# A change to a kernel

A Trainium2 kernel in Tile for eight cores. Each change is traced through the code before it is run; then its result is given, and at the end why.

## The inputs

From the reference program:

~~~python
D_MODEL = 1024
BATCH = 1
SEQ = 512
DEPTH = 2
GRID_W = 64
GLA_HEADS = 4
GLA_DK = 64
GLA_DV = 128
GLA_RANK = 16
GLA_TAU = 16.0
GLA_CHUNK = 64
NA_HEADS = 8
NA_DH = 64
WIN_H = 8
WIN_W = 16
Q_BLOCK_W = 16
K_BLOCK_W = 32
N_EXPERTS = 32
N_GROUPS = 4
EXPERTS_PER_GROUP = N_EXPERTS // N_GROUPS
TOP_K = 2
D_EXPERT = 512
MOE_BLOCK = 128
GLA_QK_W = GLA_HEADS * GLA_DK
GLA_V_W = GLA_HEADS * GLA_DV
NA_W = NA_HEADS * NA_DH
MIX_W = GLA_V_W + NA_W
IN_W = 2 * GLA_QK_W + 2 * GLA_V_W + 2 * GLA_RANK + 3 * NA_W
EPS = 1e-6
NEG = -1e30
kernel_name = "hybrid_gla_natten_grouped_moe_encoder"
_drawn_inputs = setup_float32
def setup_float32(seed: int = 0) -> dict:
    key = jax.random.key(0)
    ks = jax.random.split(key, 20)
    nrm = lambda k, s: jax.random.normal(k, s, jnp.float32)
    D = D_MODEL
    return {
        "x": nrm(ks[0], (BATCH, SEQ, D)),
        "c": nrm(ks[1], (BATCH, D)),
        "w_ada": nrm(ks[2], (DEPTH, D, 6 * D)) * (0.5 * D ** -0.5),
        "b_ada": nrm(ks[3], (DEPTH, 6 * D)) * 0.02,
        "attn_norm": 1.0 + 0.05 * nrm(ks[4], (DEPTH, D)),
        "ffn_norm": 1.0 + 0.05 * nrm(ks[5], (DEPTH, D)),
        "w_in": nrm(ks[6], (DEPTH, D, IN_W)) * D ** -0.5,
        "gla_gate_w": nrm(ks[7], (DEPTH, 2, GLA_RANK, GLA_QK_W)) * GLA_RANK ** -0.5,
        "gla_gate_b": 0.1 * nrm(ks[8], (DEPTH, 2, GLA_QK_W)),
        "gla_out_norm": 1.0 + 0.05 * nrm(ks[9], (DEPTH, GLA_DV)),
        "na_q_norm": 1.0 + 0.05 * nrm(ks[10], (DEPTH, NA_DH)),
        "na_k_norm": 1.0 + 0.05 * nrm(ks[11], (DEPTH, NA_DH)),
        "na_rpb": 0.02 * nrm(ks[12], (DEPTH, NA_HEADS, 2 * WIN_H - 1, 2 * WIN_W - 1)),
        "w_out": nrm(ks[13], (DEPTH, MIX_W, D)) * MIX_W ** -0.5,
        "router_w": nrm(ks[14], (D, N_EXPERTS)) * D ** -0.5,
        "router_b": 0.01 * nrm(ks[15], (N_EXPERTS,)),
        "w1": nrm(ks[16], (DEPTH, N_EXPERTS, D, D_EXPERT)) * D ** -0.5,
        "w3": nrm(ks[17], (DEPTH, N_EXPERTS, D, D_EXPERT)) * D ** -0.5,
        "w2": nrm(ks[18], (DEPTH, N_EXPERTS, D_EXPERT, D)) * D_EXPERT ** -0.5,
    }
def setup_float32(seed=0):
    import zlib
    import numpy as np
    out = dict(_drawn_inputs(seed))
    spreads = {}
    factors = {'na_q_norm': 8.0, 'na_k_norm': 4.388, 'na_rpb': 8.0}
    for name, (base, spread) in spreads.items():
        noise = np.random.default_rng([zlib.crc32(name.encode()), seed]).standard_normal(out[name].shape)
        drawn = base * np.exp(spread * noise) if base else spread * noise
        out[name] = __import__('jax').numpy.asarray(drawn.astype(out[name].dtype))
    for name, factor in factors.items():
        out[name] = (out[name] * factor).astype(out[name].dtype)
    return out
def setup_inputs():
    return {k: jnp.asarray(v).astype(jnp.bfloat16) for k, v in setup_float32(0).items()}
~~~

## The kernel

This version passes the check below. Parts that the changes do not touch are left out, as marked.

~~~python
import numpy as np
import ml_dtypes
import concourse.bass as bass
from concourse import mybir
F32 = mybir.dt.float32
BF = mybir.dt.bfloat16
U16 = mybir.dt.uint16
FP = mybir.dt.float16
ACTF = mybir.ActivationFunctionType
ALU = mybir.AluOpType
AX = mybir.AxisListType
RG = [list(range(8))]
C = 64
I32 = mybir.dt.int32
EPS = 1e-6
NEG = -1e30
BLK = [0, 8, 24, 32]
def input_shard_spec():
    eight = ("core_a", "core_b", "hbm")
    return {
        "gla_gate_w": (None, None, None, ("core_a", "core_b")),
        "gla_gate_b": (None, None, ("core_a", "core_b")),
        "na_rpb": (None, eight, None, None),
        "w1": (None, eight, None, None),
        "w3": (None, eight, None, None),
        "w2": (None, eight, None, None),
    }
def _consts():
    t = np.arange(128)
    a, b = t[:, None], t[None, :]
    cols = {}
    cols["ident"] = (a == b)
    cols["anti"] = (a + b == 127)
    cols["trif"] = ((a <= b).astype(np.float32) - (a <= 63)) / 16
    cols["trib"] = ((a >= b).astype(np.float32) - (a >= 64)) / 16
    cols["ef"] = (a > b) / 16
    cols["eb"] = (a < b) / 16
    cols["scf"] = np.stack([np.ones(128), t <= 63], 1) / 16
    cols["scb"] = np.stack([np.ones(128), t >= 64], 1) / 16
    same = (a // 64) == (b // 64)
    cols["bd64"] = same / 64
    cols["bones"] = same
    cols["btri"] = same & (a < b)
    cols["ones"] = np.ones((128, 128))
    cols["mkb"] = a > b
    cols["iota"] = np.broadcast_to(np.arange(1, 2 * C + 1)[None], (128, 2 * C))
    cols["thr"] = np.broadcast_to(64 * np.arange(7)[None], (128, 7))
    cols["i04"] = np.broadcast_to(np.arange(4)[None], (128, 4))
    m = np.zeros((128, 3, 8, 32), np.float32)
    for ty, n in enumerate([0, 1, 3]):
        q = 16 * n + np.arange(16)
        cs = np.clip(q - 8, 0, 48)
        kc = BLK[n] + np.arange(32)
        ok = (kc[None] >= cs[:, None]) & (kc[None] < cs[:, None] + 16)
        mm = np.where(ok, 0.0, NEG)
        for p in range(128):
            m[127 - p, ty] = mm[8 * (p // 64) + p % 8][None]
    cols_nam = m.reshape(128, 768)
    off, arrs, o = {}, [], 0
    for k, v in cols.items():
        v = np.asarray(v, np.float32)
        off[k] = (o, o + v.shape[1])
        o += v.shape[1]
        arrs.append(v)
    nam = np.asarray(cols_nam, np.float32).astype(ml_dtypes.bfloat16)
    return np.concatenate(arrs, 1).astype(ml_dtypes.bfloat16), off, nam
DUMP = None
def kernel(tc, ins, outs):
    nc = tc.nc
    pid = nc.sync.partition_id()
    pe, act, dve, pool, sp = nc.tensor, nc.scalar, nc.vector, nc.gpsimd, nc.sync
    from contextlib import ExitStack
    st = ExitStack()
    with st:
        EN = mybir.EngineType
# ... lines 76 to 81 left out
        def T(shape, dt=F32, tag=None, bufs=None, name=None):
            return sb.tile(list(shape), dt, tag=tag or name, name=name or tag, bufs=bufs)
        def PS(name="b", dt=F32):
            return ps.tile([128, 512 if dt == F32 else 1024], dt, tag="b", name=name)
        def dump(nm, ap):
            if DUMP is not None and nm in DUMP:
                dd = nc.dram_tensor("d_" + nm, list(ap.shape), ap.dtype)
                sp.dma_start(out=dd[tuple(slice(None) for _ in ap.shape)], in_=ap)
        def mm(out, lhsT, rhs, start, stop, **kw):
            return pe.matmul(out, lhsT, rhs, start=start, stop=stop, skip_group_check=True, **kw)
        wmz = T([128, 128], BF, name="wmz")
        dve.memset(wmz[:], 0.0)
        wps = pw.tile([128, 512], F32, name="wps")
        def warm(n):
            for _ in range(n):
                mm(wps[:].rearrange("p (a c) -> p a c", a=4), wmz[:], wmz[:].unsqueeze(1).to_broadcast([128, 4, 128]), True, True)
        carr, coff, namarr = _consts()
        cdram = nc.inline_tensor(carr, name="kconsts")
        namd = nc.inline_tensor(namarr, name="knam")
        cst = T([128, carr.shape[1]], BF, name="cst")
        bcol = T([128, 96], F32, name="bcol")
        def CC(k):
            return cst[:, coff[k][0]:coff[k][1]]
        ident, ones = CC("ident"), CC("ones")
        def gate(dma, on):
            tc.add_manual_dep(dma.ins, on.ins.name, mybir.DependencyInfo(mybir.DependencyClass.Sync, mybir.DependencyReason.DATA), reason="load order")
        pend, hist, win = [], [], [0]
        def ld(out, in_):
            d = sp.dma_start(out=out, in_=in_)
            while pend:
                gate(d, pend.pop())
            if win[0]:
                if len(hist) >= win[0]:
                    gate(d, hist[-win[0]])
                hist.append(d)
            return d
        def after(inst):
            pend[:] = [inst]
        zt = T([16, 64], BF, name="zt")
        pool.memset(zt[:], 0.0)
        rpb = [nc.dram_tensor(f"rpbpad{l}", [16, 64], BF) for l in range(2)]
        xtok = T([128, 4, 1024], BF, tag="g8", bufs=4, name="xtok")
        def load_wada(l, part):
            n, off = ((256, 0), (512, 2048))[part]
            w = T([128, 8, n], BF, tag=f"wada{part}")
            src = ins["w_ada"][l].rearrange("(p k) c -> p k c", p=128)
            for h in range(2 + 2 * part):
                q = 4 - 2 * part
                ld(w[:, q * h:q * h + q], src[:, q * h:q * h + q, bass.ds(pid * n + off, n)])
            return w
        def load_fm1(l, w):
            src = ins["w_in"][l].rearrange("(k p) c -> p k c", p=128)
            w["fm"] = T([128, 8, 3, 128], BF, tag="wfm")
            ld(w["fm"][:, :, 1, 0:64], src[:, :, bass.ds(pid * 64 + 1568, 64)])
            ld(w["fm"][:, :, 1, 64:128], src[:, :, bass.ds(pid * 64 + 2080, 64)])
        def load_win_a(l, split=False):
            w = {}
            src = ins["w_in"][l].rearrange("(k p) c -> p k c", p=128)
# ... lines 140 to 151 left out
        def load_win_b(l, w, between=lambda: None):
            src = ins["w_in"][l].rearrange("(k p) c -> p k c", p=128)
            hg = (pid // 2) * 64
            if "fm" not in w:
                load_fm1(l, w)
            ld(w["zv"][:, :, 128:192], src[:, :, bass.ds(pid * 64 + 512, 64)])
            ld(w["zv"][:, :, 192:256], src[:, :, bass.ds(hg + 256, 64)])
            between()
            ld(w["fm"][:, :, 0, 0:64], src[:, :, bass.ds(hg, 64)])
            ld(w["fm"][:, :, 2, 0:64], src[:, :, bass.ds(pid * 64 + 1024, 64)])
            ld(w["fm"][:, :, 2, 64:128], src[:, :, bass.ds(pid * 64 + 2592, 64)])
        def dup_win(w):
            pool.tensor_copy(w["fm"][:, :, 0, 64:128], w["zv"][:, :, 192:256])
        def load_wout(l):
            big = T([128, 4, 4, 1024], BF, tag="w2b", name="wout")
            w = big[:, 0:2].rearrange("p a k c -> p (a k) c")
            for h in range(2):
                src = ins["w_out"][l, h * 512:(h + 1) * 512].rearrange("(s p) c -> p s c", p=64)
                for g in range(4):
                    ld(w[h * 64:h * 64 + 64, 2 * g:2 * g + 2], src[:, 2 * g:2 * g + 2])
            return w
        def load_mats(l, ws, *which, hs=(0, 4)):
            for e, i in which:
                nm = ("w1", "w3", "w2")[i]
                n = (8, 8, 4)[i]
                if nm not in ws:
                    ws[nm] = T([128, 4, n, 4096 // n], BF, tag=nm + "b", name=nm)
                src = ins[nm][l, e].rearrange("(k p) c -> p k c", p=128)
                for h in range(*hs):
                    q = n // 4
                    ld(ws[nm][:, e, q * h:q * h + q], src[:, q * h:q * h + q])
        def ldx(t, eng):
            eng.dma_start(out=xtok[:, t], in_=ins["x"][0].rearrange("(t p) f -> p t f", p=128)[:, t])
# ... lines 185 to 201 left out
            def __init__(self, outs_, n):
                self.st = ExitStack()
                self.cc = self.st.enter_context(tc.collective(replica_groups=RG, shared_outs=outs_, sems=n))
                self.i, self.q = 0, []
            def send(self, out, in_, **kw):
                sem = self.cc.sems[self.i]
                self.i += 1
                inc = self.cc.remote_dma_broadcast_einops(out, in_, remote_sem=sem, **kw)
                self.q.append((sem, inc, out))
                return len(self.q) - 1
            def wait(self, j):
                sem, inc, out = self.q[j]
                self.cc.wait_inc(sem, inc, acquire=[out])
            def close(self):
                self.st.close()
        dum = T([1, 8], F32, name="dum")
        def tick():
            return pool.memset(dum[:], 0.0)
# ... lines 220 to 225 left out
        PT = T([128, 3, 512], BF, name="PT")
# ... lines 227 to 236 left out
        def sq_act(t, lo, hi, c):
            junk = T([128, 1024], BF, tag="f2", bufs=8, name="junk")
            act.activation(junk[:, lo:hi], xtok[:, t, lo:hi], ACTF.Square, accum_out=ss4[:, c:c + 1])
        def sq_dve(t, lo, hi, c):
            junk = T([128, 1024], BF, tag="f2", bufs=8, name="junk")
            dve.scalar_tensor_tensor(junk[:, lo:hi], xtok[:, t, lo:hi], 1.0, xtok[:, t, lo:hi], ALU.mult, ALU.mult, accum_out=ss4[:, c:c + 1])
# ... lines 243 to 246 left out
        def xnorm(t):
            return dve.tensor_scalar(xn[:, t], xtok[:, t], rs4[:, t:t + 1], None, ALU.mult)
# ... lines 249 to 254 left out
        def mod_mv(l, w, part, cp=dve.tensor_copy):
            n = (2, 4)[part]
            mp = PS("mp")
            for k in range(8):
                for j in range(n):
                    mm(mp[:, j:j + 1], w[:, k, j * 128:(j + 1) * 128], cact[:, k:k + 1], k == 0 and j == 0, k == 7)
            ms = T([128, n], F32, tag=f"modsend{part}", bufs=2)
            return ms, cp(ms[:], mp[:, 0:n])
        def mod_half(mp, w, k0, k1):
            for k in range(k0, k1):
                for j in range(4):
                    mm(mp[:, j:j + 1], w[:, k, j * 128:(j + 1) * 128], cact[:, k:k + 1], k == 0 and j == 0, k == 7)
        MODP = dict(repeat="R p j -> S p R j")
        def mod_post(l, part, mod):
            n = (2, 4)[part]
            mv = mod[:].rearrange("p r j -> p (r j)")
            o = 48 * l + 16 * part
            dve.tensor_tensor(mv, mv, bcol[:, o:o + 8 * n], ALU.add)
            return mv
        def mod_a(l, mod):
            mv = mod_post(l, 0, mod)
            s1 = T([128, 8], F32, tag="s1", bufs=2)
            dve.scalar_tensor_tensor(s1[:], mv[:, 8:16], 1.0, vcol[:, 8 * l:8 * l + 8], ALU.add, ALU.mult)
            return dict(sh1=mv[:, 0:8], s1=s1)
        def mod_b(l, mod, d):
            mv = mod_post(l, 1, mod)
            d.update(g1=mv[:, 0:8], sh2=mv[:, 8:16], sc2=mv[:, 16:24], g2=mv[:, 24:32])
        def mod_c(l, d):
            s2 = T([128, 8], F32, tag="s2", bufs=2)
            dve.scalar_tensor_tensor(s2[:], d["sc2"], 1.0, vcol[:, 16 + 8 * l:24 + 8 * l], ALU.add, ALU.mult)
            wr = T([128, 8, 32], F32, tag="wr", bufs=1)
            pool.tensor_tensor(wr[:], rw32[:], s2[:].unsqueeze(2).to_broadcast([128, 8, 32]), ALU.mult)
            cp = PS("cp")
            for k in range(8):
                mm(cp[0:64, 0:32], d["sh2"][:, k:k + 1].to_broadcast([128, 64]), rw32[:, k, :], k == 0, k == 7)
            cvec = T([64, 32], F32, tag="cvec", bufs=2)
            dve.tensor_copy(cvec[:], cp[0:64, 0:32])
            d["s2"], d["wr"], d["cvec"] = s2, wr, cvec
        def prep_wz_a(w, mid=lambda: None):
            tp = PS("tp", BF)
            for k in range(8):
                pe.transpose(tp[0:32, k * 128:(k + 1) * 128], w["lf"][:, k, :], ident)
            mid()
            lt = T([32, 8, 128], BF, tag="f2", bufs=8, name="lt")
            act.copy(lt[:], tp[0:32, :].rearrange("p (k c) -> p k c", k=8))
            return lt
        def prep_wz_b(w, lt):
            zps = []
            for h in range(2):
                zp = PS("zp")
                for k in range(4):
                    mm(zp[:, k * 128:(k + 1) * 128], lt[:, 4 * h + k, :], w["gw"][:], True, True)
                zps.append(zp)
            return zps
        def prep_wz_c(w, zps, engs):
            for h in range(2):
                engs[h](w["zv"][:, 4 * h:4 * h + 4, 0:128], zps[h][:].rearrange("p (k c) -> p k c", k=4))
        hpt = [PS("hp", FP) for _ in range(4)]
        hps = [hpt[k // 2][:, (k % 2) * 512:(k % 2) * 512 + 512] for k in range(8)]
        def hp_t(t):
            for k in range(8):
                pe.transpose(hps[k][:, t * 128:t * 128 + 128], xn[:, t, k * 128:(k + 1) * 128], idh[:])
        sq_act(2, 0, 1024, 2)
        sq_dve(3, 0, 512, 3)
        act.activation(ce[:], cT[:], ACTF.Exp, scale=-1.0)
        dve.tensor_scalar(ce[:], ce[:], 1.0, None, ALU.add)
        dve.reciprocal(ce[:], ce[:])
# ... lines 322 to 325 left out
        xnorm(2)
        i_g = xnorm(3)
        hp_t(0)
        hp_t(1)
# ... lines 330 to 337 left out
        lt0 = prep_wz_a(win0)
        hp_t(2)
        hp_t(3)
        zps0 = prep_wz_b(win0, lt0)
        mod0 = mod_a(0, mda)
        after(ia)
        nam = T([128, 768], BF, tag="f2", bufs=8, name="nam")
        vrow2 = T([22, 128], BF, tag="h1", bufs=10, name="vrow2")
        def f_mid():
            ld(vrow2[16:18, 0:64], ins["na_q_norm"][:, :])
            ld(vrow2[16:18, 64:128], ins["na_k_norm"][:, :])
            ld(cst[:, 128:], cdram[:, 128:])
            ld(nam[:], namd[:, :])
        load_win_b(0, win0, f_mid)
        biasT = []
        for l in range(2):
            bt = T([128, 8, 64], BF, tag="h1", bufs=10, name="biasT")
            for b in range(2):
                base = rpb[l][0:1, 8 * b:8 * b + 1]
                src = bass.AP(base.tensor, base.offset, [[64, 8], [1, 8], [1, 512]])
                pool.dma_start(out=bt[64 * b:64 * b + 64].rearrange("p a c -> p (a c)"), in_=src)
            biasT.append(bt)
        ld(vrow2[0:16], ins["ffn_norm"][:, :].rearrange("l (k p) -> (l k) p", p=128))
        for h in range(2):
            ld(vrow2[18:22, 64 * h:64 * h + 64], ins["gla_out_norm"][:, :].rearrange("l (a d) -> (l a) d", a=2))
        xo_tok = T([64, 1024], BF, tag="f2", bufs=8, name="xo_tok")
        ld(xo_tok[:], ins["x"][0, bass.ds(pid * 64, 64), :])
        rwb = T([128, 8, 32], BF, tag="h1", bufs=10, name="rwb")
        ld(rwb[:], ins["router_w"][:, :].rearrange("(k p) e -> p k e", p=128))
        rbrow = T([1, 32], BF, name="rbrow")
        ld(rbrow[:], ins["router_b"][:].unsqueeze(0))
        wadab = [load_wada(0, 1)]
        win1 = {}
# ... lines 371 to 376 left out
        for k in range(8):
            if k in (0, 1, 7):
                act.activation(hT[:, k, :], hps[k], ACTF.Identity, bias=mod0["sh1"][:, k:k + 1], scale=mod0["s1"][:, k:k + 1])
            else:
                dve.tensor_scalar(hT[:, k, :], hps[k], mod0["s1"][:, k:k + 1], mod0["sh1"][:, k:k + 1], ALU.mult, ALU.add)
        prep_wz_c(win0, zps0, (act.copy, dve.tensor_copy))
# ... lines 383 to 385 left out
        xT0 = T([128, 8, 64], F32, tag="xT", bufs=2)
        for l in range(2):
            b2 = T([128, 3, 256], BF, name=f"biasM{l}")
            for ty in range(3):
                pool.tensor_tensor(b2[:, ty].rearrange("p (b k c) -> p k b c", b=4, k=8),
                                   biasT[l][:, :, [16, 8, 0][ty]:[16, 8, 0][ty] + 32].rearrange("p k (b c) -> p k b c", b=4),
                                   nam[:].rearrange("p (a k b c) -> p a k b c", a=3, k=8, b=4)[:, ty], ALU.add)
            biasT[l] = b2
        pool.tensor_copy(rw32[:], rwb[:])
        md = {}
        def gap0():
            mod_b(0, md[0], mod0)
            xp = PS("xp", BF)
            for k in range(8):
                pe.transpose(xp[:, k * 64:(k + 1) * 64], xo_tok[:, k * 128:(k + 1) * 128], ident[0:64, 0:64])
            act.copy(xT0[:], xp[:, 0:512].rearrange("p (k t) -> p k t", k=8))
            rbp = PS("rbp")
            mm(rbp[0:64, 0:32], ones[0:1, 0:64], rbrow[:], True, True)
            dve.tensor_copy(rbb[:], rbp[0:64, 0:32])
            warm(2)
            mod_c(0, mod0)
            warm(2)
        def gap1():
            warm(2)
            mod_b(1, md[1], mod1)
            mod_c(1, mod1)
            warm(4)
        def mixer(l, hT, w, bt, gap, hook, hook2):
            def fm(i, mid_=lambda: None, mid2=lambda: None):
                o = PS("fm")
                for k in ((0, 2, 1, 3, 4, 5, 7, 6) if l == 0 and i == 1 else range(8)):
                    rhs = hT[:, k, :]
                    if i >= 1:
                        rhs = rhs.rearrange("p (r b c) -> p b r c", r=8, b=8)
                    if k == 4:
                        mid_()
                    if k == 6 and i == 2:
                        mid2()
                    mm(o[:], w["fm"][:, k, i, :], rhs, k == 0, k == (6 if l == 0 and i == 1 else 7))
                return o
# ... lines 426 to 437 left out
            def zvt(t):
                o = zv[t // 2][:, (t % 2) * 256:(t % 2) * 256 + 256]
                for k in range(8):
                    mm(o, hT[:, k, t * 128:(t + 1) * 128], w["zv"][:, k, :], k == 0, False)
                mm(o[:, 0:128], ones[0:1, 0:128], w["gb"][:], False, True)
# ... lines 443 to 461 left out
            P = T([128, 4, 256], FP, tag="f2", bufs=8, name="Pna")
# ... lines 463 to 472 left out
            def pmax(h):
                dve.tensor_reduce(nmax[:, 2 * h:2 * h + 2], nas[h][:].rearrange("p (j k) -> p j k", j=2), AX.X, ALU.max, negate=True)
            def pexp(h):
                for j in range(2):
                    n = 2 * h + j
                    act.activation(P[:, n], nas[h][:, j * 256:(j + 1) * 256], ACTF.Exp, bias=nmax[:, n:n + 1], accum_out=nsum[:, n:n + 1])
            def pnorm(h):
                dve.reciprocal(nsum[:, 2 * h:2 * h + 2], nsum[:, 2 * h:2 * h + 2])
                for n in (2 * h, 2 * h + 1):
                    dve.tensor_scalar(P[:, n], P[:, n], nsum[:, n:n + 1], None, ALU.mult)
# ... lines 483 to 527 left out
            def ups():
                for c in range(4):
                    mm(upv[0:64, c, :], kh[:, c, 0, :], vk[:, c, 0, :], True, True)
                    mm(upv[64:128, 3 - c, :], kh[:, c, 1, :], vk[:, c, 0, :], True, True)
            ptp = PS("ptp", FP)
            def ptps():
                for i in range(8):
                    pe.transpose(ptp[:, i * 128:(i + 1) * 128], P[:, i // 2, 128 * (i % 2):128 * (i % 2) + 128], idh[:])
            ggp = fm(2, ups, ptps)
            U = T([128, 3, 64], F32, tag="U")
# ... lines 538 to 566 left out
            PT = T([128, 8, 128], FP, tag="f2", bufs=8, name="PTna")
# ... lines 568 to 589 left out
            i_s = act.copy(send[0:64, :, 0:64], og[0:64, :].rearrange("p (r t) -> p r t", r=8))
            ex.send(recv[:], send[:], rearrange="R p S f -> S p R f")
            hook2(tick())
            ex.wait(0)
# ... lines 594 to 596 left out
            gap()
            return recv
        def attn_out(l, recv, xT, mod, wout):
            rv = recv[0:64].rearrange("p (h a) f -> p h a f", a=2)
            sqr = T([64, 4, 2, 64], BF, tag="h1", bufs=10, name="sqr")
            act.activation(sqr[:, :, 0], rv[:, :, 0, 0:64], ACTF.Square)
# ... lines 603 to 607 left out
            for a in range(2):
                mm(sp4[0:64, 0:256], ones[0:64, 0:64], sqr[:, :, a, :], a == 0, a == 1)
            warm(4)
            s4 = T([64, 4, 64], F32, tag="h1", bufs=10, name="s4")
            rsqrt(nc, act, s4[:], sp4[0:64, 0:256].rearrange("p (h t) -> p h t", h=4), 1.0 / 128, 64 * EPS)
            for h in range(2):
                dve.tensor_tensor(rv[:, 2 * h:2 * h + 2, :, 0:64], rv[:, 2 * h:2 * h + 2, :, 64:128], s4[:, 2 * h:2 * h + 2].unsqueeze(2).to_broadcast([64, 2, 2, 64]), ALU.mult)
            x1 = T([128, 8, 64], F32, tag="xT", bufs=2)
            sq = T([128, 8, 64], BF, tag="h1", bufs=10, name="sqo")
            for h in range(2):
                if h == 0:
                    b0 = PS("wo")
                    bk = [b0[:, 64 * m:64 * m + 64] for m in range(4)]
                else:
                    b0, b1 = PS("wo"), PS("wo")
                    bk = [b0[:, 0:64], b0[:, 64:128], b1[:, 0:64], b1[:, 64:128]]
                for s, m in [(s, m) for s in range(4) for m in range(4)] + [(s, m) for p in (0, 2) for s in range(4, 8) for m in (p, p + 1)]:
                    mm(bk[m], wout[:, s, (4 * h + m) * 128:(4 * h + m + 1) * 128], recv[:, s, 0:64], s == 0 and (m == 0 or h == 1 and m == 2), s == 7)
                for m in range(4):
                    k = 4 * h + m
                    dve.scalar_tensor_tensor(x1[:, k], bk[m], mod["g1"][:, k:k + 1], xT[:, k], ALU.mult, ALU.add)
                    if m % 2:
                        act.activation(sq[:, k - 1:k + 1], x1[:, k - 1:k + 1], ACTF.Square)
            return x1, sq
        def ssum(sq, tok):
            p = PS("ssq")
            for k in range(8):
                mm(p[:, 0:64], ones, sq[:, k, :], k == 0, k == 7)
            if tok:
                for k in range(8):
                    mm(p[0:64, 64:65], sq[:, k, :], ones[:, 0:1], k == 0, k == 7)
            r = T([128, 65], F32, tag="rsd")
            n = 65 if tok else 64
            if tok:
                act.activation(r[:, 0:64], p[:, 0:64], ACTF.Ln, scale=1.0 / 1024, bias=EPS)
                act.activation(r[0:64, 64:65], p[0:64, 64:65], ACTF.Ln, scale=1.0 / 1024, bias=EPS)
                act.activation(r[0:64, 64:65], r[0:64, 64:65], ACTF.Exp, scale=-0.5)
                act.activation(r[:, 0:64], r[:, 0:64], ACTF.Exp, scale=-0.5)
            else:
                rsqrt(nc, act, r[:, 0:64], p[:, 0:64], 1.0 / 1024, EPS)
            return r
        def moe(l, x1, sq1, mod, ws, last, hook, mida, midb, mide, late, lasth):
            lp = PS("lp")
            r = None
            Gr = T([128, 8, 4], BF, tag="Gr")
            h2a = T([128, 8, 512], FP, tag="g8", bufs=4, name="h2all")
            ex = Exch([Gr[:], h2a[:]], 3)
            p, p2 = PS("ssq"), PS("ssq2")
            for h in range(2):
                for k in range(4 * h, 4 * h + 4):
                    mm(lp[0:64, 0:32], x1[:, k, :], mod["wr"][:, k, :], k == 0, k == 7)
                for k in range(4 * h, 4 * h + 4):
                    mm(p2[0:64, 0:1], sq1[:, k, :], ones[:, 0:1], k == 0, k == 7)
                for k in range(4 * h, 4 * h + 4):
                    mm(p[:, 0:64], ones, sq1[:, k, :], k == 0, k == 7)
            warm(5)
            r = T([128, 65], F32, tag="rsd")
            act.activation(r[0:64, 64:65], p2[0:64, 0:1], ACTF.Ln, scale=1.0 / 1024, bias=EPS)
            act.activation(r[0:64, 64:65], r[0:64, 64:65], ACTF.Exp, scale=-0.5)
            act.activation(r[:, 0:64], p[:, 0:64], ACTF.Ln, scale=1.0 / 1024, bias=EPS)
            act.activation(r[:, 0:64], r[:, 0:64], ACTF.Exp, scale=-0.5)
            rb = lambda a, b: r[:, 0:64].unsqueeze(1).to_broadcast([128, b - a, 64])
            h2 = T([128, 8, 64], FP, tag="h1", bufs=10, name="h2own")
            for a in (0, 4):
                pool.tensor_tensor(h2[:, a:a + 4], x1[:, a:a + 4], rb(a, a + 4), ALU.mult)
            lg = T([64, 32], F32, tag="lg")
            dve.scalar_tensor_tensor(lg[:], lp[0:64, 0:32], r[0:64, 64:65], mod["cvec"][:], ALU.mult, ALU.add)
            act.activation(lg[:], lg[:], ACTF.Exp, scale=-1.0)
            g4 = lambda ap: ap.rearrange("p (g e) -> p g e", g=4)
            dve.tensor_scalar(lg[:], lg[:], 1.0, None, ALU.add)
            dve.reciprocal(lg[:], lg[:])
            sel = T([64, 4, 8], F32, tag="sel")
            dve.tensor_tensor(sel[:], g4(lg[:]), g4(rbb[:]), ALU.add)
            m8 = T([64, 4, 8], F32, tag="m8")
            for g in range(4):
                dve.max(m8[:, g], sel[:, g])
            gs = T([64, 4], F32, tag="gs")
            gm = T([64, 1], F32, tag="gm")
            dve.tensor_tensor(gs[:], m8[:, :, 0], m8[:, :, 1], ALU.add)
            dve.tensor_reduce(gm[:], gs[:], AX.X, ALU.max)
            dve.tensor_scalar(gs[:], gs[:], gm[:], 1e30, ALU.is_lt, ALU.mult)
            dve.tensor_tensor(gs[:], gs[:], m8[:, :, 1], ALU.add)
            mk = T([64, 4, 8], F32, tag="mk")
            dve.tensor_tensor(mk[:], sel[:], gs[:].unsqueeze(2).to_broadcast([64, 4, 8]), ALU.is_ge)
            gsum = T([64, 1], F32, tag="gsum")
            dve.scalar_tensor_tensor(mk[:], mk[:], 1.0, g4(lg[:]), ALU.mult, ALU.mult, accum_out=gsum[:])
            dve.reciprocal(gsum[:], gsum[:])
            G = T([128, 32], BF, tag="G")
            for h in range(2):
                i_g = dve.tensor_scalar(G[64 * h:64 * h + 64], mk[:].rearrange("p g e -> p (g e)"), gsum[:], None, ALU.mult)
            dump(f"G{l}", G[:])
            tp = PS("tkp", FP)
            for k in range(8):
                h, j = k // 4, k % 4
                pe.transpose(tp[64 * h:64 * h + 64, j * 128:(j + 1) * 128], h2[:, k, :], idh[:])
            ht = T([128, 512], FP, tag="h1", bufs=10, name="htok")
            act.copy(ht[:], tp[:, 0:512])
            ex.send(Gr[:], G[:], rearrange="R p (S e) -> S p R e")
            ex.send(h2a[:, :, 0:256], ht[:, 0:256], repeat="R p f -> S p R f")
            ex.send(h2a[:, :, 256:512], ht[:, 256:512], repeat="R p f -> S p R f")
            i_g = tick()
            ex.wait(0)
            ex.wait(1)
            ex.wait(2)
            ex.close()
            mida()
            msk = T([128, 32], BF, tag="msk")
            hook(i_g)
            dve.tensor_scalar(msk[:], Gr[:].rearrange("p r e -> p (r e)"), 0.0, None, ALU.is_gt)
            rk = PS("rk")
            mm(rk[:, 0:32], CC("btri"), msk[:], True, False)
            for d in range(1, 8):
                mm(rk[:, 4 * d:32], CC("bones"), msk[:, 0:32 - 4 * d], False, d == 7)
            for R in range(8):
                mm(rk[:, 64:68], CC("bones"), msk[:, 4 * R:4 * R + 4], False, R == 7)
            r1 = T([128, 32, 2], FP, tag="r1")
            dve.scalar_tensor_tensor(r1[:], rk[:, 0:32].unsqueeze(2).to_broadcast([128, 32, 2]), 1.0,
                                     msk[:].unsqueeze(2).to_broadcast([128, 32, 2]), ALU.add, ALU.mult)
            P = T([128, 8, 4, C], BF, tag="g8", bufs=4, name="P")
            iov = CC("iota").rearrange("p (c b) -> p c b", b=2).unsqueeze(1)
            def onehot(q):
                pq = P[:, 2 * q:2 * q + 2].rearrange("p r e (c b) -> p (r e) c b", b=2)
                dve.tensor_tensor(pq, iov[:, :, 0:C // 2].to_broadcast([128, 8, C // 2, 2]),
                                  r1[:, 8 * q:8 * q + 8, :].unsqueeze(2).to_broadcast([128, 8, C // 2, 2]), ALU.is_equal)
            onehot(0)
            cnt = T([128, 4], F32, tag="cnt")
            cmx = T([128, 1], F32, tag="cmx")
            hot = T([128, 4], F32, tag="hot")
            hix = T([128, 2], F32, tag="hix")
            hii = T([128, 2], I32, tag="hii")
            ovr = T([128, 4], F32, tag="ovr")
            r4 = T([128, 8, 2], BF, tag="r4")
            r4e = T([128, 8, 2, 4], BF, tag="r4e")
            g4 = T([64, 8], BF, tag="g4")
            g4e = T([64, 8, 4], BF, tag="g4e")
            hbc = hot[:].unsqueeze(1)
            dve.scalar_tensor_tensor(cnt[:], CC("i04"), 0.125, rk[:, 64:68], ALU.mult, ALU.add)
            onehot(1)
            dve.tensor_reduce(cmx[:], cnt[:], AX.X, ALU.max)
            onehot(2)
            dve.tensor_scalar(hot[:], cnt[:], cmx[:], None, ALU.is_ge)
            onehot(3)
            dve.tensor_tensor(r4e[:], r1[:].rearrange("p (r e) b -> p r b e", e=4), hbc.unsqueeze(1).to_broadcast([128, 8, 2, 4]), ALU.mult)
            dve.tensor_reduce(r4[:], r4e[:], AX.X, ALU.add)
            P4 = T([128, 8, C], BF, tag="h1", bufs=10, name="P4")
            dve.tensor_tensor(P4[:].rearrange("p r (c b) -> p r c b", b=2), iov[:, :, C // 2:C].to_broadcast([128, 8, C // 2, 2]),
                              r4[:].unsqueeze(2).to_broadcast([128, 8, C // 2, 2]), ALU.is_equal)
            dve.scalar_tensor_tensor(r4e[:, 0, 0, :], hot[:], 1.0, CC("i04"), ALU.mult, ALU.mult, accum_out=hix[:, 0:1])
            dve.scalar_tensor_tensor(ovr[:], hot[:], -float(C), cnt[:], ALU.mult, ALU.add)
            dve.tensor_reduce(hix[:, 1:2], ovr[:], AX.X, ALU.max)
            dve.tensor_copy(hii[:], hix[:])
            midb()
            PG = T([64, 32, C], BF, tag="g8", bufs=4, name="PG")
            PG4 = T([64, 8, C], BF, tag="h1", bufs=10, name="PG4")
            pool.tensor_tensor(PG[:], P[0:64].rearrange("p r e c -> p (r e) c"),
                               Gr[0:64].rearrange("p r e -> p (r e)").unsqueeze(2).to_broadcast([64, 32, C]), ALU.mult)
            pool.tensor_tensor(g4e[:], Gr[0:64], hot[0:64].unsqueeze(1).to_broadcast([64, 8, 4]), ALU.mult)
            def ptrans():
                for ti in range(2):
                    tp = PS("ptt", BF)
                    for R in range(8):
                        pe.transpose(tp[:, R * 64:R * 64 + 64], PG[:, 4 * R + 2 * ti:4 * R + 2 * ti + 2, :].rearrange("p e c -> p (e c)"), ident[0:64, 0:64])
                    (dve.tensor_copy, act.copy)[ti](PT[:, ti], tp[:, 0:512])
            def ptrans4():
                tp = PS("ptt", BF)
                for R in range(8):
                    pe.transpose(tp[0:64, R * 64:R * 64 + 64], PG4[:, R, :], ident[0:64, 0:64])
                act.copy(PT[0:64, 2], tp[0:64, 0:512])
            def ada(eng, out, k, in_):
                s_, b_ = mod["s2"][:, k:k + 1], mod["sh2"][:, k:k + 1]
                if eng is act:
                    act.activation(out[:, k], in_, ACTF.Identity, bias=b_, scale=s_)
                else:
                    dve.tensor_scalar(out[:, k], in_, s_, b_, ALU.mult, ALU.add)
            XT = T([128, 8, 4 * C], FP, tag="g8", bufs=4, name="XT")
            for g in range(2):
                A, B = PS("gA"), PS("gB")
                for i in range(2):
                    j = 2 * g + i
                    for R in range(8):
                        mm(A[:, 256 * i:256 * i + 256], h2a[0:64, R, j * 128:(j + 1) * 128], P[0:64, R].rearrange("p e c -> p (e c)"), R == 0, R == 7)
                        mm(B[:, 256 * i:256 * i + 256], h2a[64:128, R, j * 128:(j + 1) * 128], P[64:128, R].rearrange("p e c -> p (e c)"), R == 0, R == 7)
                for i in range(2):
                    ada(act, XT, 2 * g + i, A[:, 256 * i:256 * i + 256])
                    ada(dve, XT, 2 * g + i + 4, B[:, 256 * i:256 * i + 256])
            dve.tensor_reduce(g4[:], g4e[:], AX.X, ALU.add)
            pool.tensor_tensor(PG4[:], P4[0:64], g4[:].unsqueeze(2).to_broadcast([64, 8, C]), ALU.mult)
            XT4 = T([128, 8, C], FP, tag="h1", bufs=10, name="XT4")
            A, B = PS("gA"), PS("gB")
            for j in range(4):
                for R in range(8):
                    mm(A[:, C * j:C * j + C], h2a[0:64, R, j * 128:(j + 1) * 128], P4[0:64, R], R == 0, R == 7)
                    mm(B[:, C * j:C * j + C], h2a[64:128, R, j * 128:(j + 1) * 128], P4[64:128, R], R == 0, R == 7)
            for j in range(4):
                ada(act, XT4, j, A[:, C * j:C * j + C])
                ada(dve, XT4, j + 4, B[:, C * j:C * j + C])
            def silu(h1, h3, n, p, sg=None, hm=None):
                if sg is None:
                    sg = T([128, 512], F32, tag="f2", bufs=8, name="sg")
                    hm = T([128, 512], BF, tag="h1", bufs=10, name="hm")
                sv = sg[0:p, 0:n]
                act.activation(sv, h1, ACTF.Exp, scale=-1.0)
                act.activation(sv, sv, ACTF.Ln, bias=1.0)
                act.activation(sv, sv, ACTF.Exp, scale=-1.0)
                dve.tensor_tensor(sv, sv, h1, ALU.mult)
                dve.tensor_tensor(hm[0:p, 0:n], sv, h3, ALU.mult)
                return hm
            def extra_passes(OV, w1, w3, w2):
                b1, b2 = PS("xa"), PS("xb")
# ... lines 817 to 824 left out
                X = T([64, 1024], FP, tag="f2", bufs=8, name="X")
# ... lines 826 to 849 left out
                    dve.scalar_tensor_tensor(itr[:, 0:4], oh[:], 1.0, CC("i04"), ALU.mult, ALU.mult, accum_out=rmx[:, 1:2])
# ... lines 851 to 891 left out
            def g1(e):
                h1, h3 = PS("h1"), PS("h3")
                for w, h in ((w1, h1), (w3, h3)):
                    for m in range(4):
                        for k in range(8):
                            mm(h[:, m * C:(m + 1) * C], w[:, e, k, m * 128:(m + 1) * 128], XT[:, k, e * C:(e + 1) * C], k == 0, k == 7)
                hms[e] = silu(h1[:, 0:4 * C], h3[:, 0:4 * C], 4 * C, 128)
            def g1x():
                h1, h3 = PS("h1"), PS("h3")
                for w, h in ((w1, h1), (w3, h3)):
                    for k in range(8):
                        mm(h[0:64, :], XT4[:, k, :], w[:, bass.ds(hv, 1), k, :].rearrange("p a c -> p (a c)"), k == 0, k == 7)
                        mm(h[64:128, :], XT[:, k, 3 * C:4 * C], w[:, 3, k, :], k == 0, k == 7)
                return silu(h1[:], h3[:], 512, 128)
            def trx(hm4):
                tp = PS("hmt", BF)
                for m in range(4):
                    pe.transpose(tp[:, 128 * m:128 * m + 128], hm4[:, m * 128:(m + 1) * 128], ident)
                hT4 = T([128, 4, 2 * C], BF, tag="h1", bufs=10, name="hT4")
                dve.tensor_copy(hT4[:], tp[:, 0:512].rearrange("p (m c) -> p m c", m=4))
                return hT4
            def g2(p, hT4=None):
                hsl = lambda i, m: hT4[:, m, C:2 * C] if 2 * p + i == 3 else hms[2 * p + i][:, m * C:(m + 1) * C]
                yps = [PS("yp"), PS("yp")]
                for m in range(4):
                    for nh in range(2):
                        for i in range(2):
                            mm(yps[nh][64 * i:64 * i + 64, :], hsl(i, m), w2[:, 2 * p + i, m, nh * 512:(nh + 1) * 512], m == 0, m == 3)
                for nh, yp in enumerate(yps):
                    (act.copy if nh == 0 else dve.tensor_copy)(y[:, p, nh * 512:(nh + 1) * 512], yp[:])
            def g2x(hT4):
                for nh in range(2):
                    yp = PS("yp")
                    for m in range(4):
                        mm(yp[0:64, :], hT4[:, m, 0:C], w2[:, bass.ds(hv, 1), m, nh * 512:(nh + 1) * 512].rearrange("p a c -> p (a c)"), m == 0, m == 3)
                    (act.copy if nh == 0 else dve.tensor_copy)(y4[0:64, nh * 512:(nh + 1) * 512], yp[0:64, :])
# ... lines 928 to 930 left out
            OV = T([128, 8, 512], BF, tag="g8", bufs=4, name="OV")
# ... lines 932 to 936 left out
            YR = YRt[:, 0].rearrange("p a c -> p (a c)")
# ... lines 938 to 955 left out
            def comb(k, es):
                if k not in cbs:
                    cbs[k] = PS("cb")
                for e in es:
                    if e < 2:
                        mm(cbs[k][:], y[:, e, k * 128:(k + 1) * 128], PT[:, e, :], e == 0, False)
                    else:
                        mm(cbs[k][:], y4[:, k * 128:(k + 1) * 128], PT[:, 2, :], False, True)
# ... lines 964 to 968 left out
            PCS = ((0, 2), (2, 4), (4, 6), (6, 8)) if last else ((0, 4), (4, 6), (6, 8))
            YV = lambda t, a, b, nm: t[:, a * 512:b * 512].rearrange(f"p ({nm} f) -> p {nm} f", **{nm: 8})
# ... lines 971 to 987 left out
            def ysum(a, b):
                hs = slice(a, b)
                yp = PS("ysum")
                n = (b - a) * 64
                for R in range(8):
                    mm(yp[:, 0:n], ident, YR[:, a * 512 + R * n:a * 512 + R * n + n], R == 0, R == 7)
                dve.tensor_tensor(x2[:, hs], yp[:, 0:n].rearrange("p (m t) -> p m t", t=64), x1[:, hs], ALU.add)
# ... lines 995 to 1002 left out
                def emit(i):
                    a, b = PCS[i]
                    tp = PS("xop", BF)
                    for k in range(2):
                        pe.transpose(tp[0:64, k * 128:(k + 1) * 128], x2[:, a + k, :], ident)
                    xo = T([64, 512], BF, tag="h1", bufs=10, name="xo")
                    act.copy(xo[:, 0:256], tp[0:64, 0:256])
                    if i >= 2:
                        ex.wait(ids[i - 2])
                    ids.append(ex.send(fin[i], xo[:, 0:256], repeat="R p f -> S p R f"))
# ... lines 1013 to 1024 left out
        def hk0(i_):
            pass
        def hk1(i_):
            after(i_)
            load_mats(0, moe0, (0, 1), hs=(2, 4))
            load_mats(0, moe0, (1, 0), (1, 1), (2, 0))
        def hk2(i_):
            after(i_)
            load_mats(0, moe0, (2, 1), (3, 0), (3, 1), (0, 2), (1, 2), (2, 2), (3, 2))
            st1["wada"] = load_wada(1, 0)
            win1.update(load_win_a(1))
            load_win_b(1, win1)
        def mida0():
            warm(9)
        def midb0():
            warm(2)
        def mide0():
            pass
        def late1():
            md["msa"], _ = mod_mv(1, st1["wada"], 0)
        def lasth0():
            after(tick())
            wadab.append(load_wada(1, 1))
        mod1 = {}
        moe1 = {}
        recv = mixer(0, hT, win0, biasT[0], gap0, hk0, hk1)
        x1, sq1 = attn_out(0, recv, xT0, mod0, wout0)
# ... lines 1052 to 1076 left out
        def hk4(i_):
            after(i_)
            load_mats(1, moe1, (1, 1), (2, 0), (2, 1))
        def hk5(i_):
            after(i_)
            load_mats(1, moe1, (3, 0), (3, 1), (0, 2), (1, 2), (2, 2), (3, 2))
        recv = mixer(1, hT1, win1, biasT[1], gap1, hk0, hk4)
        x3, sq3 = attn_out(1, recv, x2, mod1, st1["wout"])
        dump("x3", x3[:])
        moe(1, x3, sq3, mod1, moe1, True, hk5, lambda: warm(9), lambda: warm(2), lambda: None, lambda: None, lambda: None)
def rsqrt(nc, act, out, in_, scale, eps):
    act.activation(out, in_, ACTF.Ln, scale=scale, bias=eps)
    act.activation(out, out, ACTF.Exp, scale=-0.5)
~~~

## The check

Each version is built for the chip and then run in the instruction-level simulator with its race detector on. The run must end, and the outputs must be finite and agree with the reference within bounds. A version can fail by a data race, a semaphore race, a deadlock, NaN or inf, wrong values, a read of memory that it has not written, or a refusal by the build. The simulator fills memory that was never written with NaN and refuses most reads of bytes that still belong to an earlier tile. Tile gives a tile its slot at its first write; tiles of one tag take their slots in the order in which the code first writes them, while other ready work may be reordered; a deadlock over slots is found when the kernel is built. The race detector takes semaphore waits and drains, with what follows from them, as order. Queue order serves between TensorE's matmuls and transposes, except in the row-tile case below; on another engine it does not order a compute instruction's write after an earlier compute instruction's read, whatever the distance. It also counts as data races, when nothing orders them, two engines on one PSUM bank and 32-partition quadrant, reads included; two matmuls from different row tiles of one tiling mode into one bank and quadrant; and two Pool instructions in which different Q7 cores both read or both write the same 16 partitions, the cores being counted from each operand's start partition. A wait on an engine's compute instruction covers its earlier compute instructions. Most reads of SBUF or PSUM bytes last written under another tensor's name are refused, padding included.

## Change 1, to the kernel above

~~~diff
--- before.py
+++ after.py
@@ -38,15 +38,12 @@
     cols["scf"] = np.stack([np.ones(128), t <= 63], 1) / 16
     cols["scb"] = np.stack([np.ones(128), t >= 64], 1) / 16
     same = (a // 64) == (b // 64)
-    cols["bd64"] = same / 64
-    cols["bones"] = same
     cols["btri"] = same & (a < b)
-    cols["ones"] = np.ones((128, 128))
     cols["mkb"] = a > b
     cols["iota"] = np.broadcast_to(np.arange(1, 2 * C + 1)[None], (128, 2 * C))
     cols["thr"] = np.broadcast_to(64 * np.arange(7)[None], (128, 7))
     cols["i04"] = np.broadcast_to(np.arange(4)[None], (128, 4))
-    m = np.zeros((128, 3, 8, 32), np.float32)
+    m = np.zeros((128, 3, 32), np.float32)
     for ty, n in enumerate([0, 1, 3]):
         q = 16 * n + np.arange(16)
         cs = np.clip(q - 8, 0, 48)
@@ -54,8 +51,8 @@
         ok = (kc[None] >= cs[:, None]) & (kc[None] < cs[:, None] + 16)
         mm = np.where(ok, 0.0, NEG)
         for p in range(128):
-            m[127 - p, ty] = mm[8 * (p // 64) + p % 8][None]
-    cols_nam = m.reshape(128, 768)
+            m[127 - p, ty] = mm[8 * (p // 64) + p % 8]
+    cols_nam = m.reshape(128, 96)
     off, arrs, o = {}, [], 0
     for k, v in cols.items():
         v = np.asarray(v, np.float32)
@@ -100,7 +97,19 @@
         namd = nc.inline_tensor(namarr, name="knam")
         cst = T([128, carr.shape[1]], BF, name="cst")
         bcol = T([128, 96], F32, name="bcol")
+        built = {}
+        for nm, v in (("ones", 1.0), ("bones", 1.0), ("bd64", 1.0 / 64)):
+            b_ = T([128, 128], BF, name="c" + nm)
+            if nm == "ones":
+                pool.memset(b_[:], v)
+            else:
+                pool.memset(b_[:], 0.0)
+                for h in range(2):
+                    pool.memset(b_[64 * h:64 * h + 64, 64 * h:64 * h + 64], v)
+            built[nm] = b_[:]
         def CC(k):
+            if k in built:
+                return built[k]
             return cst[:, coff[k][0]:coff[k][1]]
         ident, ones = CC("ident"), CC("ones")
         def gate(dma, on):
@@ -341,7 +350,7 @@
         zps0 = prep_wz_b(win0, lt0)
         mod0 = mod_a(0, mda)
         after(ia)
-        nam = T([128, 768], BF, tag="f2", bufs=8, name="nam")
+        nam = T([128, 96], BF, tag="f2", bufs=8, name="nam")
         vrow2 = T([22, 128], BF, tag="h1", bufs=10, name="vrow2")
         def f_mid():
             ld(vrow2[16:18, 0:64], ins["na_q_norm"][:, :])
@@ -389,7 +398,7 @@
             for ty in range(3):
                 pool.tensor_tensor(b2[:, ty].rearrange("p (b k c) -> p k b c", b=4, k=8),
                                    biasT[l][:, :, [16, 8, 0][ty]:[16, 8, 0][ty] + 32].rearrange("p k (b c) -> p k b c", b=4),
-                                   nam[:].rearrange("p (a k b c) -> p a k b c", a=3, k=8, b=4)[:, ty], ALU.add)
+                                   nam[:].rearrange("p (a b c) -> p a b c", a=3, b=4)[:, ty].unsqueeze(1).to_broadcast([128, 8, 4, 8]), ALU.add)
             biasT[l] = b2
         pool.tensor_copy(rw32[:], rwb[:])
         md = {}
@@ -615,14 +624,13 @@
             x1 = T([128, 8, 64], F32, tag="xT", bufs=2)
             sq = T([128, 8, 64], BF, tag="h1", bufs=10, name="sqo")
             for h in range(2):
-                if h == 0:
-                    b0 = PS("wo")
-                    bk = [b0[:, 64 * m:64 * m + 64] for m in range(4)]
-                else:
-                    b0, b1 = PS("wo"), PS("wo")
-                    bk = [b0[:, 0:64], b0[:, 64:128], b1[:, 0:64], b1[:, 64:128]]
-                for s, m in [(s, m) for s in range(4) for m in range(4)] + [(s, m) for p in (0, 2) for s in range(4, 8) for m in (p, p + 1)]:
-                    mm(bk[m], wout[:, s, (4 * h + m) * 128:(4 * h + m + 1) * 128], recv[:, s, 0:64], s == 0 and (m == 0 or h == 1 and m == 2), s == 7)
+                b0, b1 = PS("wo"), PS("wo")
+                bk = [b0[:, 0:64], b0[:, 64:128], b1[:, 0:64], b1[:, 64:128]]
+                for g in range(2):
+                    for p in (0, 2):
+                        for s in range(4 * g, 4 * g + 4):
+                            for m in (p, p + 1):
+                                mm(bk[m], wout[:, s, (4 * h + m) * 128:(4 * h + m + 1) * 128], recv[:, s, 0:64], s == 0 and m == p, s == 7)
                 for m in range(4):
                     k = 4 * h + m
                     dve.scalar_tensor_tensor(x1[:, k], bk[m], mod["g1"][:, k:k + 1], xT[:, k], ALU.mult, ALU.add)
@@ -654,8 +662,9 @@
             ex = Exch([Gr[:], h2a[:]], 3)
             p, p2 = PS("ssq"), PS("ssq2")
             for h in range(2):
-                for k in range(4 * h, 4 * h + 4):
-                    mm(lp[0:64, 0:32], x1[:, k, :], mod["wr"][:, k, :], k == 0, k == 7)
+                for q in (4 * h, 4 * h + 2):
+                    for k in (q, q + 1):
+                        mm(lp[0:64, 0:32], x1[:, k, :], mod["wr"][:, k, :], k == 0, k == 7)
                 for k in range(4 * h, 4 * h + 4):
                     mm(p2[0:64, 0:1], sq1[:, k, :], ones[:, 0:1], k == 0, k == 7)
                 for k in range(4 * h, 4 * h + 4):
@@ -683,18 +692,18 @@
                 dve.max(m8[:, g], sel[:, g])
             gs = T([64, 4], F32, tag="gs")
             gm = T([64, 1], F32, tag="gm")
+            mk = T([64, 4, 8], F32, tag="mk")
+            gsum = T([64, 1], F32, tag="gsum")
             dve.tensor_tensor(gs[:], m8[:, :, 0], m8[:, :, 1], ALU.add)
+            dve.tensor_tensor(mk[:], sel[:], m8[:, :, 1:2].to_broadcast([64, 4, 8]), ALU.is_ge)
             dve.tensor_reduce(gm[:], gs[:], AX.X, ALU.max)
-            dve.tensor_scalar(gs[:], gs[:], gm[:], 1e30, ALU.is_lt, ALU.mult)
-            dve.tensor_tensor(gs[:], gs[:], m8[:, :, 1], ALU.add)
-            mk = T([64, 4, 8], F32, tag="mk")
-            dve.tensor_tensor(mk[:], sel[:], gs[:].unsqueeze(2).to_broadcast([64, 4, 8]), ALU.is_ge)
-            gsum = T([64, 1], F32, tag="gsum")
-            dve.scalar_tensor_tensor(mk[:], mk[:], 1.0, g4(lg[:]), ALU.mult, ALU.mult, accum_out=gsum[:])
+            dve.tensor_tensor(mk[:], mk[:], g4(lg[:]), ALU.mult)
+            dve.scalar_tensor_tensor(mk[:], gs[:].unsqueeze(2).to_broadcast([64, 4, 8]), gm[:], mk[:], ALU.is_ge, ALU.mult, accum_out=gsum[:])
             dve.reciprocal(gsum[:], gsum[:])
             G = T([128, 32], BF, tag="G")
-            for h in range(2):
-                i_g = dve.tensor_scalar(G[64 * h:64 * h + 64], mk[:].rearrange("p g e -> p (g e)"), gsum[:], None, ALU.mult)
+            mkv = mk[:].rearrange("p g e -> p (g e)")
+            act.activation(G[64:128], mkv, ACTF.Copy, scale=gsum[:])
+            dve.tensor_scalar(G[0:64], mkv, gsum[:], None, ALU.mult)
             dump(f"G{l}", G[:])
             tp = PS("tkp", FP)
             for k in range(8):
@@ -718,8 +727,9 @@
             mm(rk[:, 0:32], CC("btri"), msk[:], True, False)
             for d in range(1, 8):
                 mm(rk[:, 4 * d:32], CC("bones"), msk[:, 0:32 - 4 * d], False, d == 7)
+            rc = PS("rc")
             for R in range(8):
-                mm(rk[:, 64:68], CC("bones"), msk[:, 4 * R:4 * R + 4], False, R == 7)
+                mm(rc[:, 0:4], CC("bones"), msk[:, 4 * R:4 * R + 4], R == 0, R == 7)
             r1 = T([128, 32, 2], FP, tag="r1")
             dve.scalar_tensor_tensor(r1[:], rk[:, 0:32].unsqueeze(2).to_broadcast([128, 32, 2]), 1.0,
                                      msk[:].unsqueeze(2).to_broadcast([128, 32, 2]), ALU.add, ALU.mult)
@@ -741,12 +751,12 @@
             g4 = T([64, 8], BF, tag="g4")
             g4e = T([64, 8, 4], BF, tag="g4e")
             hbc = hot[:].unsqueeze(1)
-            dve.scalar_tensor_tensor(cnt[:], CC("i04"), 0.125, rk[:, 64:68], ALU.mult, ALU.add)
             onehot(1)
+            dve.scalar_tensor_tensor(cnt[:], CC("i04"), 0.125, rc[:, 0:4], ALU.mult, ALU.add)
+            onehot(2)
             dve.tensor_reduce(cmx[:], cnt[:], AX.X, ALU.max)
-            onehot(2)
+            onehot(3)
             dve.tensor_scalar(hot[:], cnt[:], cmx[:], None, ALU.is_ge)
-            onehot(3)
             dve.tensor_tensor(r4e[:], r1[:].rearrange("p (r e) b -> p r b e", e=4), hbc.unsqueeze(1).to_broadcast([128, 8, 2, 4]), ALU.mult)
             dve.tensor_reduce(r4[:], r4e[:], AX.X, ALU.add)
             P4 = T([128, 8, C], BF, tag="h1", bufs=10, name="P4")
@@ -782,11 +792,11 @@
             XT = T([128, 8, 4 * C], FP, tag="g8", bufs=4, name="XT")
             for g in range(2):
                 A, B = PS("gA"), PS("gB")
-                for i in range(2):
-                    j = 2 * g + i
-                    for R in range(8):
-                        mm(A[:, 256 * i:256 * i + 256], h2a[0:64, R, j * 128:(j + 1) * 128], P[0:64, R].rearrange("p e c -> p (e c)"), R == 0, R == 7)
-                        mm(B[:, 256 * i:256 * i + 256], h2a[64:128, R, j * 128:(j + 1) * 128], P[64:128, R].rearrange("p e c -> p (e c)"), R == 0, R == 7)
+                for R in range(8):
+                    for i in range(2):
+                        j = 2 * g + i
+                        for bk, h in ((A, slice(0, 64)), (B, slice(64, 128))):
+                            mm(bk[:, 256 * i:256 * i + 256], h2a[h, R, j * 128:(j + 1) * 128], P[h, R].rearrange("p e c -> p (e c)"), R == 0 and i == 0, R == 7)
                 for i in range(2):
                     ada(act, XT, 2 * g + i, A[:, 256 * i:256 * i + 256])
                     ada(dve, XT, 2 * g + i + 4, B[:, 256 * i:256 * i + 256])
~~~

### Trace

1. The diff in order.
 - `_consts`: drops `bd64`, `bones`, `ones`. The mask becomes (128,3,32), then 128×96.
 - New tiles `cones`, `cbones`, `cbd64` (128×128 bf16) are filled by Pool memsets, and `CC` returns them.
 - `nam` becomes [128,96] in tag `f2`. The `biasM` add broadcasts it over k.
 - `attn_out`: two `wo` banks for each h, in a new matmul order.
 - `moe`: `lp` loop regrouped; routing mask rewritten over `mk`, `gs`, `gm`, `gsum`; `G` split between ScalarE and VectorE.
 - `rc`: a new PSUM tile of tag `b` for counts. `cnt` moves after `onehot(1)`.
 - Gather: R becomes the outer loop, with one start per bank.

2. Constant offsets. `off` is rebuilt from the remaining dict, so `btri`, `iota` and `i04` shift consistently. `ident` stays at 0:128 and the rest arrives through `ld(cst[:, 128:], cdram[:, 128:])`, both sides having the new width. The load of columns 0:128 is in unprinted lines. Space: 3 × 256 B is added and 768 B leaves `cst`, so the net is zero.

3. Values of the built tiles. `cones` is 1.0 everywhere. For `cbones`, zeros go over all, then 1.0 goes to [0:64,0:64] and [64:128,64:128], which equals `same`. `cbd64` holds 1/64, exact in bf16. Every byte is written before any matmul reads it, and Tile tracks those reads.

4. Pool neighbours. The six memsets after `cones` run in this order:
 - M1 `cbones[:]`, partitions 0–127.
 - M2 `cbones[0:64, 0:64]`.
 - M3 `cbones[64:128, 64:128]`.
 - M4 `cbd64[:]`, partitions 0–127.
 - M5 `cbd64[0:64, 0:64]`.
 - M6 `cbd64[64:128, 64:128]`.

 The check counts cores from each operand's start partition. M1 starts at 0, so core 4 writes 64–79 and core 7 writes 112–127. M3 starts at 64, so core 0 writes 64–79 and core 3 writes 112–127. M2 starts at 0, so cores 0–3 write 0–63, as in M1. M4 again has core 4 on 64–79. Different cores therefore write partitions 64–79 in the pairs M1/M3, M3/M4, M4/M6.

5. Is each pair ordered? M1/M3 and M4/M6 overlap in bytes inside one tile, so Tile sees a write after a write and can put a wait there. M3 and M4 are in different tiles, `cbones` and `cbd64`. They share no bytes, M4 reads nothing, and `cbd64` has its own tag, so no slot release has to be awaited. No printed line gives M4 a wait on M3. The Trainium skill's GPSIMD page says consecutive Pool instructions are no barrier between the Q7 cores: a core goes on to the next instruction when its own share is finished. In M3 cores 0–3 have work, while cores 4–7 have none and can enter M4 at once. Core 4 of M4 then writes partitions 64–79 while core 0 of M3 still does. The check calls that a data race, by partition group rather than by byte. Could a scheduler move something between them? Another memset such as `zt` carries no wait on M3 either.

6. Mask. `mm` is (16,32), and row `8*(p//64)+p%8` runs over 0..15, giving 32 values for `m[127-p, ty]`. Since 96 = 3·4·8, `[:, ty]` is [128,4,8] and broadcasts to [128,8,4,8]. That matches `p k b c` of the 256-wide output and the `biasT` slice. The old array repeated the same row over k, so the values agree. Both inputs start at partition 0.

7. `attn_out`, printed part. For h=0, g=0, p=0, s=0: m=0 starts `b0`, and m=1 has start False on cleared bits, so it overwrites. For p=2, m=2 starts `b1` and m=3 overwrites. Middle trip: g=1, s=4 accumulates in all four. Last: s=7 stops. Each m gets s=0..7 once, and no later start hits an open group.

8. `lp`: h=0 gives k=0,1,2,3 and h=1 gives 4..7, exactly the old sequence.

9. Routing. `m8[:, :, 1:2]` is [64,4,1], broadcast to 8. `mk` becomes 1 for the top two of each group, then is multiplied by `lg`. The last operation computes `(gs >= gm) * mk`, and `accum_out` sums it. Only the best group survives, as with the old 1e30 penalty. `gs` is no longer overwritten, so `gm` compares with the original sums. `g4` is still the lambda here; the tile of that name comes later.

10. `G`. ScalarE reads `mk[0:64]` with per-partition scale `gsum` and writes `G[64:128]`; VectorE writes `G[0:64]`. The halves are disjoint, both read the finished reciprocal, and the send reads `G` after both. ScalarE accepts a [P,1] pointer scale. The dropped `i_g` is reassigned by `i_g = tick()` before `hook(i_g)`.

11. Counts. `rk[:, 0:32]` starts at the `btri` matmul. `rc[:, 0:4]` starts at R=0 and adds R=1..7, so `cnt` gets the same sums. `cnt` is written before `cmx`, `cmx` before `hot`, and `hot` before `r4e`. VectorE reads `rc` only after R=7. `rk` and `rc` are short-lived: `rk` is freed by `r1` and `rc` by `cnt`, neither of which awaits a later bank, so no slot cycle appears.

12. Gather. For g=0, R=0, i=0: A and B each start and clear their own bank. For i=1, columns 256:512 overwrite on clear bits. R=3 adds in both halves, and R=7 ends both. The row tiles 0–63 and 64–127 go to different banks, A and B, so the cross-row-tile rule is kept. ScalarE reads A and VectorE reads B.

13. Weighing. Arithmetic, PSUM groups, shapes and space all close. What stays open is step 5: M3 against M4, where different Q7 cores write partitions 64–127 with no printed wait. It comes at the very start of the kernel, before any value could be judged. The remaining doubt is whether the detector applies this rule across tensors, or an unseen wait falls between the two. The forecast is a data race between Pool memsets.

Verdict before the run: it fails with a data race (chance of passing: 36 in 100).

### Result

The version passed the check.

## Why change 1 passed

A near version read memory that it had not written, or went out of bounds:

~~~text
concourse.bass_interp.WorkerFailure: Worker process crashed during simulation: 1 (exit code 1), 2 (exit code 1), 7 (exit code 1), 8 (exit code 1)
Worker 1 raised RuntimeError: Attempt to read data for psum tensor rc_956 (id: 44) accessed memory that's potentially conflicting with
- wo_760 (line 82, id: 37)
(The other workers' errors are in this exception's `raised`, and on stderr.)
~~~

From that version to this one:

~~~diff
--- before.py
+++ after.py
@@ -730,5 +730,5 @@
             rc = PS("rc")
             for R in range(8):
-                mm(rc[:, 0:4], CC("bones"), msk[:, 4 * R:4 * R + 4], False, R == 7)
+                mm(rc[:, 0:4], CC("bones"), msk[:, 4 * R:4 * R + 4], R == 0, R == 7)
             r1 = T([128, 32, 2], FP, tag="r1")
             dve.scalar_tensor_tensor(r1[:], rk[:, 0:32].unsqueeze(2).to_broadcast([128, 32, 2]), 1.0,
~~~

The place most easily broken is the new tile `rc = PS("rc")`. Before the change the counts went to `rk[:, 64:68]` with start False on every matmul. The `btri` matmul, `mm(rk[:, 0:32], CC("btri"), msk[:], True, False)`, protected them: its start cleared the written bits of the whole bank, so R=0 overwrote columns 64:68.

In a bank of its own, `rc` has no such earlier start. The near version kept `False` there. Its R=0 matmul met bits left set by an earlier tenant and added to that tenant's bytes. The message says so: data for `rc_956` was read where `wo_760` had last written. `R == 0` clears the bits, R=0 overwrites columns 0:4, and R=1 to 7 add, so `cnt` reads `rc[:, 0:4]` with the eight-term sum. The rule is the Trainium skill's PSUM page (a matmul without `first_mm` adds where the bit is set), and the check's refusal of bytes written under another name makes it visible. On a chip the near version would risk wrong counts; not run.

The new memsets raised no report. The overlapping writes inside each tile are dependencies that Tile tracks.

The trace in hindsight. Step 5 went wrong. It took the absence of a printed wait as proof that nothing orders `pool.memset(b_[64 * h:64 * h + 64, 64 * h:64 * h + 64], v)` on `cbones` before `pool.memset(b_[:], 0.0)` on `cbd64`. The core numbers in step 4 are right. The check's rule goes by partitions, not bytes, so separate tiles do not by themselves excuse the pair. What was assumed is that M4 runs with no wait after M3: Tile places the waits when the kernel is built, and the printed code does not show them. The pass shows only that the pair was not reported; no run isolates the reason.

Step 13 then let this one open doubt outweigh everything. Step 11 reached the right finding on `rc` from `R == 0`, but did not say what would fail without it, namely that the start on `rk` no longer covers the counts once they leave that bank.

To carry over. When an accumulation is moved out of a shared PSUM bank into its own tile, check that its first matmul now carries the start flag that another matmul in the old bank supplied. For Pool writes by different Q7 cores to the same 16 partitions, the hazard is real even on separate bytes, but the absence of a wait in the source does not show that none is placed.
